# A change to a kernel

A Trainium2 kernel in Tile. Each change is traced through the code before it is run; then its result is given, and at the end why.

## The inputs

From the reference program:

~~~python
D_MODEL = 1024
BATCH = 1
SEQ = 256
DEPTH = 2
N_MIXERS = 2
CONV_WIDTH = 3
ATTN_GROUPS = ((128, 1), (512, 4), (2048, 16))
N_GROUPS = len(ATTN_GROUPS)
HEADS_PER_GROUP = 5
HEAD_DIM = 64
ATTN_WIDTH = N_GROUPS * HEADS_PER_GROUP * HEAD_DIM
ROPE_THETA = 10000.0
D_FF = 2816
N_EXPERTS = 8
TOP_K = 2
D_FF_EXPERT = 2816
RMS_EPS = 1e-6
N_EVEN = (DEPTH + 1) // 2
N_ODD = DEPTH // 2
kernel_name = "hybrid_conv_dilated_attn_moe_adaln"
_drawn_inputs = setup_inputs
def setup_inputs(seed: int = 0) -> dict:
    key = jax.random.key(seed)
    ks = jax.random.split(key, 20)
    D, F, FE, E = D_MODEL, D_FF, D_FF_EXPERT, N_EXPERTS
    def w(k, shape, fan_in, scale=1.0):
        return jax.random.normal(k, shape, jnp.float32) * (scale * fan_in ** -0.5)
    offsets = jax.random.randint(ks[2], (BATCH, 1), 0, 1024, dtype=jnp.int32)
    return {
        "x": jax.random.normal(ks[0], (BATCH, SEQ, D), jnp.float32),
        "c": jax.random.normal(ks[1], (BATCH, D), jnp.float32),
        "positions": offsets + jnp.arange(SEQ, dtype=jnp.int32)[None, :],
        "mod_w": w(ks[3], (DEPTH, 2, D, 3 * D), D, 0.5),
        "mod_b": 0.02 * jax.random.normal(ks[4], (DEPTH, 2, 3 * D), jnp.float32),
        "norm_g": 1.0 + 0.05 * jax.random.normal(ks[5], (DEPTH, 2, D), jnp.float32),
        "conv_w_in": w(ks[6], (N_EVEN, D, 3 * D), D),
        "conv_w": w(ks[7], (N_EVEN, CONV_WIDTH, D), CONV_WIDTH),
        "conv_w_out": w(ks[8], (N_EVEN, D, D), D),
        "ffn_w_gate": w(ks[9], (N_EVEN, D, F), D),
        "ffn_w_up": w(ks[10], (N_EVEN, D, F), D),
        "ffn_w_down": w(ks[11], (N_EVEN, F, D), F),
        "attn_w_qkv": w(ks[12], (N_ODD, D, 3 * ATTN_WIDTH), D),
        "attn_w_o": w(ks[13], (N_ODD, ATTN_WIDTH, D), ATTN_WIDTH),
        "router_w": w(ks[14], (N_ODD, D, E), D),
        "moe_w_gate": w(ks[15], (N_ODD, E, D, FE), D),
        "moe_w_up": w(ks[16], (N_ODD, E, D, FE), D),
        "moe_w_down": w(ks[17], (N_ODD, E, FE, D), FE),
        "final_g": 1.0 + 0.05 * jax.random.normal(ks[18], (D,), jnp.float32),
    }
def setup_inputs(seed=0):
    import zlib
    import numpy as np
    out = dict(_drawn_inputs(seed))
    spreads = {}
    factors = {}
    for name, (base, spread) in spreads.items():
        noise = np.random.default_rng([zlib.crc32(name.encode()), seed]).standard_normal(out[name].shape)
        drawn = base * np.exp(spread * noise) if base else spread * noise
        out[name] = __import__('jax').numpy.asarray(drawn.astype(out[name].dtype))
    for name, factor in factors.items():
        out[name] = (out[name] * factor).astype(out[name].dtype)
    return out
~~~

## The kernel

This version passes the check below. Parts that the changes do not touch are left out, as marked.

~~~python
from collections import deque
from contextlib import ExitStack
import numpy as np
import concourse.bass as bass
import concourse.tile as tile
from concourse import mybir
from concourse._compat import with_exitstack
F32 = mybir.dt.float32
F32R = mybir.dt.float32r
BF16 = mybir.dt.bfloat16
I32 = mybir.dt.int32
AF = mybir.ActivationFunctionType
OP = mybir.AluOpType
AX = mybir.AxisListType
P = 128
D = 1024
S = 256
NT = S // P
KT = D // P
FF = 2816
NE = 8
NH = 15
HPG = 5
HD = 64
AW = NH * HD
EPS = 1e-6
PIECES = [(c, min(512, FF - c)) for c in range(0, FF, 512)]
LAST = [(0, 512, [(k, min(4, 22 - k)) for k in range(0, 22, 4)]),
        (512, 256, [(0, 8), (8, 8), (16, 6)]),
        (768, 256, [(0, 8), (8, 8), (16, 4), (20, 2)])]
MAGIC = 12582912.0
BIG = 1.0e30
N_RAW = 5
N_SPLIT = 3
def turn_pieces():
    whole = int("28BE60DB9391054A7F09D5F47D4D377036D8A5664F10E4107F9458EAF7AEF158", 16)
    bits = [(whole >> (256 - 2 - 12 * (j + 1))) & 0xFFF for j in range(4)]
    return [float(np.float32(b * 2.0 ** (-2 - 12 * (j + 1)))) for j, b in enumerate(bits)]
@with_exitstack
def trunk_kernel(ctx: ExitStack, tc: tile.TileContext, a, out):
    nc = tc.nc
    ve, sc, pe, gp = nc.vector, nc.scalar, nc.tensor, nc.gpsimd
    cst = ctx.enter_context(tc.tile_pool(name="cst", bufs=1))
    pers = ctx.enter_context(tc.tile_pool(name="pers", bufs=1))
    ring = ctx.enter_context(tc.tile_pool(name="ring", bufs=2 * N_SPLIT))
    psum = ctx.enter_context(tc.tile_pool(name="psum", bufs=1, space=bass.MemoryType.PSUM))
    ctx.enter_context(tc.manual_schedule())
    def f32(ap):
        return ap.bitcast(F32)
    def mm_tile():
        return psum.tile([P, 1024], F32, name="mm", tag="mm", bufs=3)
    def tp_tile():
        return psum.tile([P, 512], F32, name="tp", tag="tp", bufs=2)
    def mm(o, l, r, start, stop):
        pe.matmul(o, l, r, start=start, stop=stop, skip_group_check=True)
    conv = ExitStack()
    early = conv.enter_context(tc.tile_pool(name="conv", bufs=1))
    cin = cst.tile([P, KT], F32, name="cin")
    nc.sync.dma_start(cin, a["c"].rearrange("b (p k) -> (b p) k", p=P))
    x = pers.tile([P, NT, D], F32, name="x")
    x_in = a["x"].rearrange("b (i p) d -> p (b i) d", p=P)
    cw_rows = cst.tile([24, P], F32, name="cw_rows")
    pos_i = cst.tile([P, NT], I32, name="pos_i")
    inv_f = cst.tile([P, 32], F32, name="inv_f")
    dif = cst.tile([P, P], F32, name="dif")
    gp.iota(dif, pattern=[[1, P]], base=0, channel_multiplier=-1, allow_small_or_imprecise_dtypes=True)
    ones = cst.tile([P, P], F32, name="ones")
    gp.memset(ones, 1.0)
    eps = cst.tile([P, 1], F32, name="eps")
    gp.memset(eps, 4 * EPS)
    ident = cst.tile([P, P], F32, name="ident")
    ve.tensor_scalar(ident, dif, 0.0, None, op0=OP.is_equal)
    csil = cst.tile([P, KT], F32, name="csil")
    sc.activation(csil, cin, AF.Silu)
    cb = early.tile([P, KT, 32], F32, name="cb")
    ve.tensor_copy(cb, csil[:, :, None].to_broadcast([P, KT, 32]))
    pick = [early.tile([P, P], F32, name=f"pick{n}") for n in range(2)]
    for n in range(2):
        gp.memset(pick[n], 0.0)
        for r in (64 * n, 64 * n + 32):
            gp.memset(pick[n][r:r + 1], 1.0)
    warm = cst.tile([P, 1], F32, name="warm")
    sc.activation(warm, eps, AF.Sqrt)
    class Unit:
        def __init__(self, half):
            self.half = half
            self.tiles = []
        def at(self, c0, cw, n=P):
            h, c0 = divmod(c0, self.half)
            assert c0 + cw <= self.half
            return tuple(t[:n, c0:c0 + cw] for t in self.tiles[h])
    class Stream:
        def __init__(self):
            self.items = deque()
            self.ready = deque()
            self.held = deque()
            self.slots = deque()
            for n in range(N_RAW):
                self.add_slot(f"raw{n}", lambda n=n: ring.tile([P, 2048], F32, name="raw", tag=f"raw{n}", bufs=1))
            self.late = deque()
            self.wait = False
        def add_slot(self, tag, make, once=False):
            self.slots.append((tag, make, once))
        def add_w(self, load, half, parts):
            self.items.append(("w", load, (half, parts)))
        def add_m(self, load, use):
            self.items.append(("m", load, use))
        def add_p(self, load, use):
            self.items.append(("p", load, use))
        def add_stop(self):
            self.items.append(("stop", None, None))
        def go(self):
            assert self.items[0][0] == "stop"
            self.items.popleft()
        def step(self, lo=True):
            kind, load, more = self.items.popleft()
            tag, make, once = self.slots.popleft()
            if not once:
                self.add_slot(tag, make)
            while any(callable(u) and u.tag == tag for u in self.ready):
                self.use_next()
            raw = make()
            load(raw)
            if kind == "m":
                self.late += more(raw)
                if lo:
                    self.finish()
                return
            if kind == "p":
                def use():
                    more(raw)
                use.tag = tag
                self.ready.append(use)
                return
            half, parts = more
            u = Unit(half)
            self.ready.append(u)
            for n, c0, c1 in parts:
                hi = ring.tile([P, 1024], F32R, name="whi", tag="whi")
                lo_ = ring.tile([P, 1024], F32R, name="wlo", tag="wlo")
                u.tiles.append((hi, lo_))
                sc.activation(hi[:n, :c1 - c0], raw[:n, c0:c1], AF.Copy)
                self.late.append(lambda lo_=lo_[:n, :c1 - c0], raw=raw[:n, c0:c1], hi=hi[:n, :c1 - c0]:
                                 ve.tensor_sub(lo_, raw, f32(hi)))
            if lo and not self.wait:
                self.finish()
        def finish(self, most=99):
            while self.late and most > 0:
                most -= 1
                self.late.popleft()()
        def use_next(self):
            for n, u in enumerate(self.ready):
                if callable(u):
                    del self.ready[n]
                    u()
                    return
        def room(self):
            if not self.items or self.items[0][0] == "stop":
                return False
            kind, _, more = self.items[0]
            n = len(more[1]) if kind == "w" else 0 if kind == "p" else 2
            return n + sum(len(u.tiles) for q in (self.ready, self.held) for u in q if not callable(u)) <= 2 * N_SPLIT
        def topup(self, most=99):
            n = len(self.ready)
            while self.room() and len(self.ready) - n < most:
                self.step()
        def get(self, most=99):
            while True:
                while not self.ready:
                    self.step()
                u = self.ready.popleft()
                if not callable(u):
                    break
                u()
            self.held.append(u)
            self.topup(most)
            return u
        def done(self, most=99):
            self.held.popleft()
            self.topup(most)
    st = Stream()
    def add_unit(w, k0, nk, c0, cw):
        def load(raw):
            nc.sync.dma_start(raw[:, :nk * cw].rearrange("p (k n) -> p k n", k=nk),
                              w[k0 * P:(k0 + nk) * P, c0:c0 + cw].rearrange("(k p) n -> p k n", p=P))
        n = nk * cw
        half = n // 2 if n > 1024 else n
        st.add_w(load, half, [(P, c, c + half) for c in range(0, n, half)])
    def add_row(acc, w, k):
        ve.scalar_tensor_tensor(acc, w, csil[:, k:k + 1], acc, op0=OP.mult, op1=OP.add)
    class Mod:
        def __init__(self, n):
            self.l, self.j = divmod(n, 2)
            self.w = a["mod_w"][self.l, self.j].rearrange("(p k) n -> p k n", p=P)
            self.b = a["mod_b"][self.l, self.j]
        def start_pe(self, pool, cols, dma=gp):
            self.acc = pool.tile([P, 512], F32, name="macc", bufs=2)
            self.summed = False
            gp.memset(self.acc, 0.0)
            for n, c0 in enumerate(cols):
                dma.dma_start(self.acc[64 * n:64 * n + 1], self.b[c0:c0 + 512].rearrange("(o n) -> o n", o=1))
        def add_pe(self, cols, q):
            def load(raw):
                for n, c0 in enumerate(cols):
                    nc.sync.dma_start(raw.rearrange("p (k s n) -> p k s n", k=2, s=2)[:, :, n, :],
                                      self.w[:, 2 * q:2 * q + 2, c0:c0 + 512])
            def use(raw):
                if q == 0:
                    self.sums = tp_tile()
                r = raw.rearrange("p (k s n) -> p k s n", k=2, s=2)
                for kk in range(2):
                    for n in range(2):
                        g = 32 * (2 * n + kk)
                        mm(self.sums[g:g + 32], cb[:, 2 * q + kk], r[:, kk, n], q == 0, q == 3)
                if q == 3:
                    ve.tensor_add(self.acc, self.acc, self.sums)
                    self.summed = True
            st.add_p(load, use)
        def start_ab(self):
            self.acc_ab = pers.tile([P, 2, 2, 512], F32, name="acc_ab")
            gp.memset(self.acc_ab, 0.0)
            for n in range(2):
                gp.dma_start(self.acc_ab[0:1, :, n], self.b[n * D:(n + 1) * D].rearrange("(o h n) -> o h n", o=1, h=2))
        def start_rows(self, dma=gp):
            self.A, self.B = (lambda t: (t[:, 0], t[:, 1]))(pers.tile([P, 2, D], F32, name="rows"))
            dma.dma_start(self.A[0:1], a["norm_g"][self.l, self.j].rearrange("(o n) -> o n", o=1))
            self.gb = pers.tile([P, D], F32, name="gb")
            gp.partition_broadcast(self.gb, self.A[0:1], channels=P)
        def start_g(self):
            self.acc_g = pers.tile([P, D], F32, name="acc_g")
            gp.memset(self.acc_g, 0.0)
            gp.dma_start(self.acc_g[0:1], self.b[2 * D:3 * D].rearrange("(o n) -> o n", o=1))
        def add_ab(self, h, q):
            def load(raw):
                for s in range(2):
                    c0 = s * D + h * 512
                    nc.sync.dma_start(raw.rearrange("p (k s n) -> p k s n", k=2, s=2)[:, :, s, :],
                                      self.w[:, 2 * q:2 * q + 2, c0:c0 + 512])
            def use(raw):
                r = raw.rearrange("p (k s n) -> p k s n", k=2, s=2)
                return [lambda kk=kk: add_row(self.acc_ab[:, h], r[:, kk], 2 * q + kk) for kk in range(2)]
            st.add_m(load, use)
        def add_g(self, q):
            def load(raw):
                nc.sync.dma_start(raw.rearrange("p (k n) -> p k n", k=2),
                                  self.w[:, 2 * q:2 * q + 2, 2 * D:3 * D])
            def use(raw):
                r = raw.rearrange("p (k n) -> p k n", k=2)
                return [lambda kk=kk: add_row(self.acc_g, r[:, kk], 2 * q + kk) for kk in range(2)]
            st.add_m(load, use)
        summed = False
        def rows_ab(self, h):
            c = slice(h * 512, h * 512 + 512)
            p1, p0 = tp_tile(), tp_tile()
            if self.summed:
                mm(p1, pick[1], self.acc, True, True)
                mm(p0, pick[0], self.acc, True, True)
            else:
                mm(p1, ones, self.acc_ab[:, h, 1], True, True)
                mm(p0, ones, self.acc_ab[:, h, 0], True, True)
            sc.activation(self.B[:, c], p0, AF.Copy)
            ve.scalar_tensor_tensor(self.A[:, c], p1, 1.0, self.gb[:, c], op0=OP.add, op1=OP.mult)
            self.summed = False
        def rows_g(self, hs=(0, 1)):
            if hs[0] == 0:
                self.G = pers.tile([P, D], F32, name="rowG")
            for h in hs:
                c = slice(h * 512, h * 512 + 512)
                p0 = tp_tile()
                mm(p0, ones, self.acc_g[:, c], True, True)
                sc.activation(self.G[:, c], p0, AF.Copy)
    mods = [Mod(s) for s in range(4)]
    def plan(units, extra):
        n, m, k = len(units), len(extra), 0
        for i, u in enumerate(units):
            u()
            while k < m and k * n < (i + 1) * m:
                extra[k]()
                k += 1
    def unit(*args):
        return lambda: add_unit(*args)
    def mod_ab(n, hs):
        return [lambda h=h, q=q: mods[n].add_ab(h, q) for h in hs for q in range(4)]
    def mod_g(n):
        return [lambda q=q: mods[n].add_g(q) for q in range(4)]
    w_in, w_out = a["conv_w_in"][0], a["conv_w_out"][0]
    COLS = (D, 2 * D, 0)
    def mod_pe(n, *cols):
        return [lambda q=q: mods[n].add_pe(cols, q) for q in range(4)]
    def in_order(*units):
        for u in units:
            u()
    def in_unit(n, kh, col):
        return unit(w_in, 4 * kh, 4, COLS[n] + 512 * col, 512)
# ... lines 295 to 298 left out
    ws = [in_unit(n, 1, 0) for n in range(3)] + [in_unit(n, kh, 1) for n in range(3) for kh in range(2)]
    more = mod_ab(1, (0,)) + mod_g(0)
    for w in ws:
        in_order(w, *more[:1])
        more = more[1:]
    for q in range(4):
        add_unit(w_out, 2 * q, 2, 0, D)
    def swiglu_units(wg, wu):
        us = []
        for c0, cw in PIECES:
            for w in (wg, wu):
                nk = 2048 // cw
                us += [unit(w, k0, nk, c0, cw) for k0 in range(0, KT, nk)]
        return us
    def ffn_order(us):
        return [us[0], us[2], us[1], us[3]] + us[4:]
    def down_units(wd):
        return [unit(wd, 2 * q, 2, 0, D) for q in range(FF // 256)]
# ... lines 317 to 325 left out
    QKV = [(AW, 512), (AW + 512, 448), (0, 512), (512, 448), (2 * AW, 512), (2 * AW + 512, 448)]
# ... lines 327 to 331 left out
    in_order(*os[:2], *late_g[:2], os[2])
    def load_last(raw):
        nc.sync.dma_start(raw[:, :D], w_o[6 * P:7 * P, :])
        nc.sync.dma_start(raw[:HD, D:], w_o[7 * P:AW, :])
    st.add_w(load_last, D, [(P, 0, D), (HD, D, 2 * D)])
    in_order(*late_g[2:])
    for e in range(NE):
        units = swiglu_units(a["moe_w_gate"][0, e], a["moe_w_up"][0, e])
        if e < NE - 1:
            units += down_units(a["moe_w_down"][0, e])
        else:
            units += [unit(a["moe_w_down"][0, e], k, nk, c0, cw) for c0, cw, ks in LAST for k, nk in ks]
        for u in units:
            u()
    ss = {}
    def square_sum(i, h):
        if h == 0:
            ss[i] = pers.tile([P, 2], F32, name="ss", bufs=4)
        scr = pers.tile([P, 512], F32, name="scr", tag="rtmp", bufs=2)
        sc.activation(scr, x[:, i, h * 512:h * 512 + 512], AF.Square, accum_out=ss[i][:, h:h + 1])
    def rstd_of(i):
        v = pers.tile([P, 1], F32, name="var", bufs=2)
        ve.tensor_scalar(v, ss[i][:, 0:1], ss[i][:, 1:2], 1.0 / D, op0=OP.add, op1=OP.mult)
        r = pers.tile([P, 1], F32, name="rms", bufs=2)
        sc.activation(r, v, AF.Sqrt, bias=eps, scale=4.0)
        ve.tensor_scalar(v, v, EPS, -4.0, op0=OP.add, op1=OP.mult)
        ve.reciprocal(r, r)
        t = pers.tile([P, 1], F32, name="nwt", bufs=2)
        ve.scalar_tensor_tensor(t, r, v, r, op0=OP.mult, op1=OP.mult)
        y = pers.tile([P, 1], F32, name="rstd", bufs=4)
        ve.scalar_tensor_tensor(y, t, 3.0, r, op0=OP.add, op1=OP.mult)
        return y
    def modulated(i, rstd, mod, hs, h=None):
        if h is None:
            h = pers.tile([P, D], F32, name="h", tag="h", bufs=2)
        c = slice(hs[0] * 512, hs[-1] * 512 + 512)
        ve.scalar_tensor_tensor(h[:, c], x[:, i, c], rstd, mod.A[:, c], op0=OP.mult, op1=OP.mult)
        ve.tensor_add(h[:, c], h[:, c], mod.B[:, c])
        return h
    def split_to(hi, lo, src):
        sc.activation(hi, src, AF.Copy)
        ve.tensor_sub(lo, src, f32(hi))
    def transposed(h, i, q, hT):
        p = tp_tile().rearrange("p (k t) -> p k t", k=4)
        for k in range(4):
            pe.transpose(p[:, k], h[:, (4 * q + k) * P:(4 * q + k + 1) * P], ident)
        split_to(hT[0][:, 4 * q:4 * q + 4, i * P:(i + 1) * P], hT[1][:, 4 * q:4 * q + 4, i * P:(i + 1) * P], p)
    def new_hT():
        return (pers.tile([P, KT, S], F32R, name="hTh"), pers.tile([P, KT, S], F32R, name="hTl"))
    def residual(i, h, po, mod, squares=True):
        c = slice(h * 512, h * 512 + 512)
        tmp = pers.tile([P, 512], F32, name="rtmp", tag="rtmp", bufs=2)
        ve.tensor_mul(tmp, po, mod.G[:, c])
        ve.tensor_add(x[:, i, c], x[:, i, c], tmp)
        if squares:
            square_sum(i, h)
    def wide(po, u, xT, k0, nk, cw, first, last):
        for kk in range(nk):
            k = k0 + kk
            for f in range(cw // P):
                o = po[:, f * S:(f + 1) * S]
                hi, lo = u.at(kk * cw + f * P, P)
                mm(o, hi, xT[0][:, k], first and kk == 0 and f % 2 == 0, False)
                mm(o, hi, xT[1][:, k], False, False)
                mm(o, lo, xT[0][:, k], False, last and kk == nk - 1)
    def rows(po, u, xs, first, last, cols=(0, 512)):
        n = len(xs)
        for kk, (xh, xl) in enumerate(xs):
            r = xh.shape[0]
            for c0 in cols:
                wh, wl = u.at(kk * D + c0, 512, r)
                o = po[c0 // 512]
                mm(o, xh, wh, first and kk == 0, False)
                mm(o, xh, wl, False, False)
                mm(o, xl, wh, False, last and kk == n - 1)
    def out_proj(n_units, act, after, ahead, mid, tail=N_SPLIT, start=None, each=lambda q: None, between=None):
        first, second, both = mm_tile(), mm_tile(), mm_tile()
        po = [[both[:, :512], first[:, :512]], [second[:, :512], both[:, 512:]]]
        for q in range(0, n_units - tail, 2):
            us = [st.get() for _ in range(min(2, n_units - tail - q))]
            for i in range(NT):
                if q == 0 and i == 1 and between is not None:
                    between()
                for n, u in enumerate(us):
                    rows(po[i], u, act(q + n, i), q + n == 0, False)
                    if i == NT - 1:
                        if start is not None and q + n == n_units - tail - 1:
                            start()
                        st.done()
# ... lines 421 to 423 left out
        for h in range(2):
            for u, q in zip(us, qs):
                rows(po[0], u, act(q, 0), q == 0, q == n_units - 1, (512 * h,))
            after(0, h, po[0][h])
        for h in range(2):
            for n, (u, q) in enumerate(zip(us, qs)):
                mid(h, n)
                rows(po[1], u, act(q, 1), q == 0, q == n_units - 1, (512 * h,))
                if h == 1:
                    st.done(ahead[n] if n < len(ahead) else 0)
            after(1, h, po[1][h])
    def transition(mod_prev, mod, hs=(0, 1), rs=None):
        nxt = {}
        def after(i, h, po):
            residual(i, h, po, mod_prev)
            if h == 0:
                return
            r = rstd_of(i)
            if rs is not None:
                rs[i] = r
            nxt[i] = modulated(i, r, mod, hs)
        return nxt, after
    cosw = cst.tile([P, NT, 64], F32, name="cosw")
    sinw = cst.tile([P, NT, 32], F32, name="sinw")
    order = (0, 2, 1)
    masks = [cst.tile([P, 3, (i + 1) * P], BF16, name=f"mk{i}") for i in range(NT)]
    def make_angles():
        def whole(o, i_):
            ve.tensor_scalar(o, i_, MAGIC, None, op0=OP.add)
            ve.tensor_scalar(o, o, -MAGIC, None, op0=OP.add)
        n = NT * 32
        room = pers.tile([P, 16, n], F32, name="angle", tag="rtmp", bufs=2)
        tmp, rnd, hi, lo = room[:, 0:7], room[:, 7:14], room[:, 14], room[:, 15]
        ang, t1, t2 = (rnd[:, k] for k in range(3))
        posf = cst.tile([P, NT], F32, name="posf")
# ... lines 459 to 463 left out
        ve.tensor_sub(hi, t1, t2)
        ve.tensor_sub(lo, ang, hi)
        yield
        pieces = turn_pieces()
        for k, (src, piece) in enumerate([(hi, c) for c in pieces] + [(lo, c) for c in pieces[:3]]):
            ve.tensor_scalar(tmp[:, k], src, piece, None, op0=OP.mult)
        whole(rnd, tmp)
        ve.tensor_sub(tmp, tmp, rnd)
        yield
        turn, quarter = hi, lo
        ve.tensor_reduce(turn, tmp.rearrange("p k n -> p n k"), axis=AX.X, op=OP.add)
        whole(t2, turn)
# ... lines 476 to 485 left out
    def make_masks():
        for i in range(NT):
            n = (i + 1) * P
            tmp = pers.tile([P, 2, n], I32, name="mdif", tag="rtmp", bufs=2)
            di, dm = tmp[:, 0], tmp[:, 1]
            gp.iota(di, pattern=[[-1, n]], base=i * P, channel_multiplier=1)
            tmp = pers.tile([P, 4, n], F32, name="mask", tag="h", bufs=2)
# ... lines 493 to 501 left out
    rw = cst.tile([P, KT, NE], F32, name="rw")
    col_a = cst.tile([P, KT], F32, name="col_a")
    shift = cst.tile([P, NE], F32, name="shift")
    tri = cst.tile([P, NE, NE], F32, name="tri")
    upper = cst.tile([P, P], BF16, name="upper")
    ones_b = cst.tile([P, P], BF16, name="ones_b")
    slot = None
    def make_routing():
        nonlocal slot
        nc.sync.dma_start(rw, a["router_w"][0].rearrange("(k p) e -> p k e", p=P))
        gp.iota(tri, pattern=[[1, NE], [-1, NE]], base=0, channel_multiplier=0, allow_small_or_imprecise_dtypes=True)
        ve.tensor_scalar(tri, tri, 0.0, None, op0=OP.is_gt)
        ve.tensor_scalar(upper, dif, 0.0, None, op0=OP.is_gt)
        ve.memset(ones_b, 1.0)
        slot = cst.tile([P, P], F32, name="slot", tag="dif")
        gp.iota(slot, pattern=[[1, P]], base=1, channel_multiplier=0, allow_small_or_imprecise_dtypes=True)
    pool = early
    m0 = mods[0]
    st.step()
    for i in range(NT):
        nc.sync.dma_start(x[:, i], x_in[:, i])
    m0.start_pe(pool, (0, D), nc.sync)
    m0.start_rows(nc.sync)
    st.step()
    for i in range(NT):
        for h in range(2):
            square_sum(i, h)
    rs = [rstd_of(i) for i in range(NT)]
    st.step()
    st.step()
    while st.ready:
        st.use_next()
    m0.rows_ab(0)
    m0.start_pe(pool, (512, D + 512))
    hT = new_hT()
    st.step(lo=False)
    h0 = [modulated(i, rs[i], m0, (0,)) for i in range(NT)]
    st.finish()
    st.step(lo=False)
    for i in range(NT):
        transposed(h0[i], i, 0, hT)
# ... lines 543 to 546 left out
    zT = (pool.tile([P, KT, S], F32R, name="zh"), pool.tile([P, KT, S], F32R, name="zl"))
    def conv_uc(cp, up):
        cs = pool.tile([P, 4, S], F32, name="cs", tag="cz")
        sc.activation(cs, cp.rearrange("p (f t) -> p f t", f=4), AF.Copy)
        v = pool.tile([P, 4, S + 2], F32, name="v")
        gp.memset(v[:, :, 0:2], 0.0)
        ve.tensor_mul(v[:, :, 2:], up.rearrange("p (f t) -> p f t", f=4), cs)
        return v
    def conv_sum(pc, v):
        t = pool.tile([P, 4, S], F32, name="tap")
        for f in range(4):
            sc.activation(t[:, f], v[:, f, 0:S], AF.Copy, scale=cwt[:, pc * 4 + f:pc * 4 + f + 1])
        for f in range(4):
            for w in (1, 2):
                j = w * 8 + pc * 4 + f
                ve.scalar_tensor_tensor(t[:, f], v[:, f, w:w + S], cwt[:, j:j + 1], t[:, f], op0=OP.mult, op1=OP.add)
        return t
    def conv_b(pc, bp, t):
        z = pool.tile([P, 4, S], F32, name="z", tag="cz")
        for f in (0, 2):
            fs = slice(f, f + 2)
            ve.tensor_mul(z[:, fs], bp.rearrange("p (f t) -> p f t", f=4)[:, fs], t[:, fs])
            sc.activation(zT[0][:, pc * 4 + f:pc * 4 + f + 2], z[:, fs], AF.Copy)
        for f in (0, 2):
            fs = slice(f, f + 2)
            ks = slice(pc * 4 + f, pc * 4 + f + 2)
            ve.tensor_sub(zT[1][:, ks], z[:, fs], f32(zT[0][:, ks]))
    ps = [mm_tile() for _ in range(3)]
    for n in range(3):
        u = st.get()
        if n == 2:
            m0.rows_ab(1)
            m0.start_g()
        wide(ps[n], u, hT, 0, 4, 512, True, False)
        if n == 2:
            for i in range(NT):
                modulated(i, rs[i], m0, (1,), h0[i])
        st.done()
    st.go()
    st.step(lo=False)
    for i in range(NT):
        transposed(h0[i], i, 1, hT)
# ... lines 589 to 591 left out
    cwt = cst.tile([P, 24], F32, name="cwt")
# ... lines 593 to 595 left out
    for n in range(3):
        u = st.get()
        wide(ps[n], u, hT, 4, 4, 512, False, True)
        if n == 1:
            v = conv_uc(ps[0], ps[1])
# ... lines 601 to 606 left out
    for n in range(3):
        for kh in range(2):
# ... lines 609 to 611 left out
            wide(ps[n], u, hT, 4 * kh, 4, 512, kh == 0, kh == 1)
            if kh == 1 and n == 1:
                v = conv_uc(ps[0], ps[1])
            if kh == 1 and n == 2:
                conv_b(1, ps[2], t)
            st.done()
            if kh == 1 and n == 1:
                t = conv_sum(1, v)
    rs = {}
    nxt, after = transition(m0, mods[1], (0,), rs)
    hT = new_hT()
    def start():
        mods[1].start_pe(pool, (512, D + 512))
        m0.rows_g()
        mods[1].start_g()
# ... lines 627 to 640 left out
    with tc.tile_pool(name="ffn", bufs=1) as pool:
        acts = (pool.tile([P, FF // P, S], F32R, name="ah"), pool.tile([P, FF // P, S], F32R, name="al"))
        hooks = {9: lambda: mods[1].rows_g((0,)), 10: lambda: (mods[1].rows_g((1,)), mods[2].start_g()),
                 0: make_routing}
        side = deque([make_masks(), make_angles()])
        idx = 0
        for n, (c0, cw) in enumerate(PIECES):
            nk = 2048 // cw
            pair = [mm_tile() for _ in range(2)]
            turns = [(w, k0) for w in range(2) for k0 in range(0, KT, nk)]
            for w, k0 in ffn_order(turns) if n == 0 else turns:
                u = st.get()
                if idx == 1:
# ... lines 654 to 657 left out
                if idx in hooks:
                    hooks[idx]()
                elif side and idx > 3 and next(side[0], side) is side:
                    side.popleft()
                idx += 1
            w = cw // P * S
            sg = pers.tile([P, 1024], F32, name="sgh", tag="h", bufs=2)
# ... lines 665 to 668 left out
        def after(i, h, po):
            if (i, h) == (1, 0):
                def later():
                    residual(1, 0, po, mods[1], False)
                put_off.append(later)
                return
            residual(i, h, po, mods[1])
            if (i, h) == (0, 1):
                r = rstd_of(0)
                nxt[0] = modulated(0, r, mods[2], (0,))
                modulated(0, r, mods[2], (1,), nxt[0])
        def mid(h, n):
            if (h, n) == (1, 1):
                st.step(lo=False)
                transposed(nxt[0], 0, 0, hT)
                put_off.pop()()
            if (h, n) == (1, 2):
                transposed(nxt[0], 0, 1, hT)
                square_sum(1, 0)
                st.step(lo=False)
                st.finish(2)
        def each(q):
            if q < 2:
                mods[2].rows_ab(q)
            if q == 1:
                mods[3].start_ab()
# ... lines 695 to 706 left out
    pool = attn.enter_context(tc.tile_pool(name="attn", bufs=1))
    if True:
        kT = pool.tile([P, 8, S], F32, name="kT")
        qT = pool.tile([P, 8, S], F32, name="qT")
        vv = pool.tile([P, NT, AW], F32, name="vv")
        oT = None
        pend = deque()
        def rope_post(po, i, cw, dst, b0):
            nh = cw // HD
            src = po[:, :cw].rearrange("p (h d) -> p h d", d=HD)
            r = pool.tile([P, 512], F32, name="rope", bufs=3)
            sign = -1.0 if dst is qT else 1.0
            r2 = pool.tile([P, 512], F32, name="rope2")
            rv = r[:, :cw].rearrange("p (h d) -> p h d", d=HD)
# ... lines 721 to 727 left out
            def later():
                p = tp_tile()
                nb = (cw + P - 1) // P
                for b in range(nb):
                    w = min(P, cw - b * P)
                    pe.transpose(p[:w, b * P:(b + 1) * P], r[:, b * P:b * P + w], ident)
                full = cw // P
                sc.activation(dst[:, b0:b0 + full, i * P:(i + 1) * P],
                              p[:, :full * P].rearrange("p (b t) -> p b t", t=P), AF.Copy, scale=sign)
                if full < nb:
                    sc.activation(dst[:HD, b0 + full, i * P:(i + 1) * P], p[:HD, full * P:(full + 1) * P], AF.Copy,
                                  scale=sign)
            pend.append(later)
        its = [(j, i) for j in range(HPG) for i in range(NT)]
        Ss, Ps, PTs = {}, {}, {}
        scale = HD ** -0.5
        def head(j, g):
            hd = order[g] * HPG + j
            return hd, slice(HD * (hd % 2), HD * (hd % 2) + HD)
        def scores(it):
# ... lines 748 to 750 left out
            for g in range(3):
                hd, rs_ = head(j, g)
                mm(pv[:, g, :n], qT[rs_, hd // 2, i * P:(i + 1) * P], kT[rs_, hd // 2, :n], True, True)
            s = pool.tile([P, 3, S], F32, name="s", bufs=3)
            mx = pool.tile([P, 1], F32, name="mx", bufs=3)
            den = pool.tile([P, 1], F32, name="den", bufs=3)
# ... lines 757 to 759 left out
        def expo(it):
            n = (it[1] + 1) * P
            s, mx, den = Ss[it]
            sc.activation(s[:, :, :n], s[:, :, :n], AF.Exp, bias=mx, scale=-1.0, accum_out=den)
        def norm(it):
            n = (it[1] + 1) * P
            s, mx, den = Ss[it]
            ve.reciprocal(den, den)
            ve.tensor_scalar(s[:, :, :n], s[:, :, :n], den, None, op0=OP.mult)
        def probs(it):
            s = Ss.pop(it)[0]
            n = it[1] + 1
            p = mm_tile()[:, :768].rearrange("p (g t) -> p g t", g=6)
            for g in range(3):
                for b in range(n):
                    pe.transpose(p[:, g * n + b], s[:, g, b * P:(b + 1) * P], ident)
            Ps[it] = p
        def probs_out(it):
            n = it[1] + 1
            pt = pers.tile([P, 6, P], F32, name="pt", tag="h", bufs=2)
            sc.activation(pt[:, :3 * n], Ps.pop(it)[:, :3 * n], AF.Copy)
            PTs[it] = pt
# ... lines 782 to 799 left out
        for n, (c0, cw) in enumerate(QKV):
# ... lines 801 to 809 left out
            def part(i, kh, u):
                for kk in range(4):
                    k = 4 * kh + kk
                    ts = slice(i * P, (i + 1) * P)
                    wh, wl = u.at(kk * cw, cw)
                    o = pos[i][:, :cw]
                    mm(o, hT[0][:, k, ts], wh, k == 0, False)
                    mm(o, hT[0][:, k, ts], wl, False, False)
                    mm(o, hT[1][:, k, ts], wh, False, k == KT - 1)
            def post(i):
                while len(pend) > (1 if n < 4 else 0):
                    pend.popleft()()
                if n < 4:
                    rope_post(pos[i], i, cw, kT if n < 2 else qT, 4 * (n % 2))
                else:
                    sc.activation(vv[:, i, (n - 4) * 512:(n - 4) * 512 + cw], pos[i][:, :cw], AF.Copy)
            if n == 0:
# ... lines 827 to 836 left out
                post(1)
            else:
                for kh in range(2):
                    u = st.get()
                    if n == len(QKV) - 1 and kh == 1:
                        scores(its[0])
                        expo(its[0])
                        norm(its[0])
                    for i in range(NT):
                        part(i, kh, u)
                        if kh == 1:
                            post(i)
                    st.done(0 if n == len(QKV) - 1 and kh == 1 else 99)
        def router_scale(q):
            p = tp_tile().rearrange("p (k t) -> p k t", k=4)
            for k in range(4):
                pe.transpose(p[:, k], mods[3].A[:, (4 * q + k) * P:(4 * q + k + 1) * P], ident)
            sc.activation(col_a[:, 4 * q:4 * q + 4], p[:, :, 0], AF.Copy)
            p = tp_tile().rearrange("p (k t) -> p k t", k=4)
            for k in range(4):
                pe.transpose(p[:, k], mods[3].B[:, (4 * q + k) * P:(4 * q + k + 1) * P], ident)
            bT.append(pool.tile([P, 4, P], F32, name="bT", tag="rope", bufs=3))
            sc.activation(bT[q], p, AF.Copy)
        def router_shift():
            lp = tp_tile()
            for k in range(KT):
                mm(lp[:, :NE], bT[k // 4][:, k % 4], rw[:, k], k == 0, k == KT - 1)
            ve.tensor_copy(shift, lp[:, :NE])
            ve.tensor_mul(rw, rw, col_a[:, :, None].to_broadcast([P, KT, NE]))
        bT = []
        N = len(its)
        oT = new_hT()
        def turn(n):
# ... lines 870 to 880 left out
            if n in (7, 9):
                st.step(lo=False)
            if 7 <= n < 11:
                st.finish(1)
# ... lines 885 to 888 left out
            if n == 10:
                st.add_slot("acc_ab", lambda: pers.tile([P, 2048], F32, name="raw", tag="acc_ab"))
# ... lines 891 to 896 left out
        def attn_act(q, i):
            r = []
            for k in (2 * q, 2 * q + 1):
                m = P if k < 7 else HD
                r.append((oT[0][:m, k, i * P:(i + 1) * P], oT[1][:m, k, i * P:(i + 1) * P]))
            return r
    moe = hT32 = lg = pairs = sel = gates = px = None
    def attention_end():
# ... lines 905 to 907 left out
        moe = ctx.enter_context(tc.tile_pool(name="moe", bufs=1))
        early_raw = moe.tile([P, 3, 2048], F32, name="early_raw", tag="acts")
        for n in range(3):
            st.add_slot(f"early{n}", lambda n=n: early_raw[:, n], once=True)
        hT32 = moe.tile([P, KT, S], F32, name="hT32", tag="xgl")
        lg = moe.tile([P, NT, NE], F32, name="lg")
        pairs = moe.tile([P, NT, 2, NE, NE], F32, name="pairs", tag="xgh")
        sel = moe.tile([P, NT, NE], BF16, name="sel")
        gates = moe.tile([P, NT, NE], F32, name="gates")
        px = moe.tile([P, NT, NE], F32, name="px")
    def router(i, q, lp):
        for k in range(4 * q, 4 * q + 4):
            mm(lp[:, :NE], hT32[:, k, i * P:(i + 1) * P], rw[:, k], k == 0, k == KT - 1)
    def for_router(i, q):
        p = tp_tile().rearrange("p (k t) -> p k t", k=4)
        for k in range(4):
            pe.transpose(p[:, k], x[:, i, (4 * q + k) * P:(4 * q + k + 1) * P], ident)
        sc.activation(hT32[:, 4 * q:4 * q + 4, i * P:(i + 1) * P], p, AF.Copy)
    def choose(i, lp):
# ... lines 927 to 935 left out
        rank = moe.tile([P, NE], F32, name="rank", bufs=2)
        ve.tensor_reduce(rank, gt, axis=AX.X, op=OP.add)
        ve.tensor_scalar(sel[:, i], rank, 1.5, None, op0=OP.is_lt)
    def place():
        pp = tp_tile()
        for i in range(NT):
            o = pp[:, i * NE:(i + 1) * NE]
            mm(o, upper, sel[:, i], i == 0, i == 0)
            for b in range(i):
                mm(o, ones_b, sel[:, b], False, b == i - 1)
        for i in range(NT):
            ve.scalar_tensor_tensor(px[:, i], pp[:, i * NE:(i + 1) * NE], 1.0, sel[:, i], op0=OP.add, op1=OP.mult)
    def weigh(i):
        mx = moe.tile([P, 1], F32, name="rmx", bufs=2)
        ve.tensor_reduce(mx, lg[:, i], axis=AX.X, op=OP.max, negate=True)
        ex = moe.tile([P, NE], F32, name="rex", bufs=2)
        sc.activation(ex, lg[:, i], AF.Exp, bias=mx)
        den = moe.tile([P, 1], F32, name="rden", bufs=2)
        ve.scalar_tensor_tensor(gates[:, i], ex, 1.0, sel[:, i], op0=OP.mult, op1=OP.mult, accum_out=den)
        ve.reciprocal(den, den)
        ve.tensor_scalar(gates[:, i], gates[:, i], den, None, op0=OP.mult)
    xg, Gs, GTs = {}, {}, {}
    def one_hot(pr):
        G = pers.tile([P, NT, 2, P], F32R, name="G", tag="gb")
        for i in range(NT):
            for b in range(2):
                e = 2 * pr + b
                ve.tensor_scalar(G[:, i, b], slot, px[:, i, e:e + 1], None, op0=OP.is_equal)
        Gs[pr] = G
    def gather(pr, part):
        if part == 0:
            xg[pr] = (moe.tile([P, KT, S], F32R, name="xgh"), moe.tile([P, KT, S], F32R, name="xgl", tag="xgl"))
        which, q = divmod(part, 2)
        src = (hh, hl)[which]
        G = Gs[pr]
        p = mm_tile()
        for k in range(4):
            o = p[:, k * S:(k + 1) * S]
            for i in range(NT):
                mm(o, src[:, i, (4 * q + k) * P:(4 * q + k + 1) * P], G[:, i].rearrange("p b n -> p (b n)"),
                   i == 0 and k % 2 == 0, i == NT - 1)
        dst = xg[pr][which][:, 4 * q:4 * q + 4].rearrange("p k t -> p (k t)")
        if part in (0, 1) or (pr, part) == (0, 2):
            sc.activation(dst, p, AF.Copy)
        else:
            ve.tensor_copy(dst, p)
    def gather_t(pr):
        G = Gs[pr]
        GT = moe.tile([P, 2, S], F32R, name="GT", bufs=2)
        p = tp_tile()
        for b in range(2):
            for i in range(NT):
                pe.transpose(p[:, b * S + i * P:b * S + (i + 1) * P], f32(G[:, i, b]), ident)
        sc.activation(GT.rearrange("p b t -> p (b t)"), p, AF.Copy)
        GTs[pr] = GT
    def finish_expert(e, po, hs=(0, 1), tiles=[]):
        if hs[0] == 0:
            tiles[:] = (pers.tile([P, D], F32R, name="oh", tag="acc_g"),
                        pers.tile([P, D], F32R, name="ol", tag="rtmp", bufs=2),
                        pers.tile([P, D], F32, name="og", tag="h", bufs=2))
# ... lines 996 to 1003 left out
        def back(i, h):
            l = GTs[e // 2][:, e % 2, i * P:(i + 1) * P]
            p = tp_tile()
            c = slice(h * 512, h * 512 + 512)
            mm(p, l, oh[:, c], True, False)
            mm(p, l, ol[:, c], False, True)
            ve.scalar_tensor_tensor(x[:, i, c], p, gates[:, i, e:e + 1], x[:, i, c], op0=OP.mult, op1=OP.add)
        return [lambda i=i, h=h: back(i, h) for h in hs for i in range(NT)]
    def overflow():
        wg, wu, wd = a["moe_w_gate"][0], a["moe_w_up"][0], a["moe_w_down"][0]
        ov = pers.tile([P, 1536], F32, name="ov", tag="rows")
        gov = moe.tile([P, NT, NE], F32, name="gov")
# ... lines 1016 to 1018 left out
        for i in range(NT):
            hs = pers.tile([P, D], F32, name="ovs", tag="acc_g")
# ... lines 1021 to 1027 left out
            for e in range(NE):
                for f0 in range(0, FF, 256):
                    for n, w in enumerate((wg, wu)):
                        for k in range(0, KT, 2):
                            wt = pers.tile([P, 2, 256], F32, name="ovw", tag="rtmp", bufs=2)
# ... lines 1033 to 1043 left out
                    for f in range(2):
                        r0 = f0 + f * P
                        for h in range(2):
                            wt = pers.tile([P, 512], F32, name="ovd", tag="rtmp", bufs=2)
                            nc.sync.dma_start(wt, wd[e, r0:r0 + P, h * 512:h * 512 + 512])
                            mm(po[:, h * 512:h * 512 + 512], sT[:, f], wt, r0 == 0, r0 + P == FF)
                for h in range(2):
                    c = slice(h * 512, h * 512 + 512)
                    og = pers.tile([P, 512], F32, name="ovo", tag="rtmp", bufs=2)
# ... lines 1053 to 1056 left out
    def after(i, h, po):
        nonlocal hh, hl
        if (i, h) == (1, 0):
            for_router(0, 1)
        elif (i, h) == (1, 1):
            hh = pers.tile([P, NT, D], F32R, name="hh", tag="hTh")
            hl = pers.tile([P, NT, D], F32R, name="hl", tag="hTl")
            sc.activation(hh[:, 0], nxt[0], AF.Copy)
        residual(i, h, po, mods[2])
        if (i, h) == (0, 1):
            rs[0] = rstd_of(0)
    def mid(h, n):
# ... lines 1069 to 1074 left out
        elif (h, n) == (1, 2):
            nxt[0] = pers.tile([P, D], F32, name="h", tag="h", bufs=2)
# ... lines 1077 to 1080 left out
    A, B = mods[3].A, mods[3].B
    def each(q):
        for _ in range(2):
            st.step()
    out_proj(4, attn_act, after, (), mid, each=each, between=attention_end)
    lp = tp_tile()
    router(1, 0, lp)
    for_router(1, 1)
    router(1, 1, lp)
    ve.tensor_sub(hl[:, 0], nxt[0], f32(hh[:, 0]))
    rs[1] = rstd_of(1)
    nxt[1] = pers.tile([P, D], F32, name="h", tag="h", bufs=2)
    ve.scalar_tensor_tensor(nxt[1], x[:, 1], rs[1], A, op0=OP.mult, op1=OP.mult)
    choose(1, lp)
    ve.tensor_add(nxt[1], nxt[1], B)
    st.add_slot("rows", lambda: pers.tile([P, 2048], F32, name="raw", tag="rows"))
    st.step(lo=False)
    sc.activation(hh[:, 1], nxt[1], AF.Copy)
    place()
    one_hot(0)
    ve.tensor_sub(hl[:, 1], nxt[1], f32(hh[:, 1]))
    st.finish()
    gather(0, 0)
    gather(0, 2)
    most = moe.tile([P, 1], F32, name="most")
    over = moe.tile([P, 1], I32, name="over")
    def rest():
        gather(0, 1)
        gather(0, 3)
    def for_output():
        mods[3].rows_g()
        gather_t(0)
        for i in range(NT):
            weigh(i)
        cnt = tp_tile()
        for i in range(NT):
            mm(cnt[:, :NE], ones_b, sel[:, i], i == 0, i == NT - 1)
        ve.tensor_reduce(most, cnt[:, :NE], axis=AX.X, op=OP.max)
        ve.tensor_scalar(over, most, P + 0.5, None, op0=OP.is_gt)
    def start_fg():
        nonlocal fg
        fg = pers.tile([P, D], F32, name="fg", tag="gb")
        gp.dma_start(fg[0:1], a["final_g"].rearrange("(o n) -> o n", o=1))
        gp.partition_broadcast(fg, fg[0:1], channels=P)
    acts = fg = None
    due = deque([(1, rest), (24, for_output)])
    used = 0
    def soon(n, fn):
        due.append((used + n, fn))
    def used_one():
        nonlocal used
        st.done(99 if used else 0)
        used += 1
        for _ in range(len(due)):
            when, fn = due.popleft()
            if when <= used:
                fn()
            else:
                due.append((when, fn))
    for e in range(NE):
        if e == NE - 2:
            start_fg()
        pr, b = divmod(e, 2)
        xh, xl = xg[pr]
        bs = slice(b * P, (b + 1) * P)
        for n, (c0, cw) in enumerate(PIECES):
            po = mm_tile()
            nk = 2048 // cw
            for w in range(2):
                for k0 in range(0, KT, nk):
                    quiet = e == NE - 1 and n == 3 and w == 0 and k0 == 0
                    u = st.get(0 if quiet else 99 if used else 1)
                    for kk in range(nk):
                        k = k0 + kk
                        wh, wl = u.at(kk * cw, cw)
                        o = po[:, w * 512:w * 512 + cw]
                        mm(o, xh[:, k, bs], wh, k == 0, False)
                        mm(o, xh[:, k, bs], wl, False, False)
                        mm(o, xl[:, k, bs], wh, False, k == KT - 1)
                    if quiet:
                        flag = nc.values_load(over[0:1, 0:1], min_val=0, max_val=1)
                        with tc.If(flag > 0):
                            overflow()
                    used_one()
            act = pers.tile([P, 512], F32, name="act", tag="h", bufs=2)
            sc.activation(act[:, :cw], po[:, :cw], AF.Silu)
            ve.tensor_mul(act[:, :cw], act[:, :cw], po[:, 512:512 + cw])
            def later(act=act, c0=c0, cw=cw):
                nonlocal acts
                p = tp_tile()
                nf = cw // P
                for f in range(nf):
                    pe.transpose(p[:, f * P:(f + 1) * P], act[:, f * P:(f + 1) * P], ident)
                if acts is None:
                    acts = moe.tile([P, 2, FF], F32R, name="acts")
                split_to(acts[:, 0, c0:c0 + cw], acts[:, 1, c0:c0 + cw], p[:, :cw])
            soon(4 if e == 0 and n == 0 else 2, later)
        if b == 1 and e < NE - 1:
            one_hot(pr + 1)
        def act_e(k):
            return acts[:, 0, k * P:(k + 1) * P], acts[:, 1, k * P:(k + 1) * P]
        if e == NE - 1:
            break
        po = mm_tile()
        for q in range(FF // 256):
            u = st.get()
            rows((po[:, :512], po[:, 512:]), u, [act_e(2 * q), act_e(2 * q + 1)], q == 0, q == FF // 256 - 1)
            used_one()
            if b == 1:
                if 2 <= q < 6:
                    gather(pr + 1, q - 2)
                elif q == 6:
                    gather_t(pr + 1)
        for n, fn in enumerate(finish_expert(e, po)):
            soon(3 + n, fn)
    sums = moe.tile([P, NT, len(LAST)], F32, name="sums")
    y = moe.tile([P, NT, D], F32, name="y", tag="xgl")
    og = pers.tile([P, D], F32, name="og", tag="h", bufs=2)
    cols = [slice(c0, c0 + cw) for c0, cw, _ in LAST]
    pos = []
    def gated(n):
        ve.tensor_mul(og[:, cols[n]], pos[n], mods[3].G[:, cols[n]])
    def last_back(n, i):
        c = cols[n]
        p = tp_tile()[:, :c.stop - c.start]
        mm(p, f32(GTs[NE // 2 - 1][:, 1, i * P:(i + 1) * P]), og[:, c], True, True)
        ve.scalar_tensor_tensor(x[:, i, c], p, gates[:, i, NE - 1:NE], x[:, i, c], op0=OP.mult, op1=OP.add)
    def last_sum(n, i):
        c = cols[n]
        scr = pers.tile([P, 512], F32, name="scr", tag="rtmp", bufs=2)
        sc.activation(scr[:, :c.stop - c.start], x[:, i, c], AF.Square, accum_out=sums[:, i, n:n + 1])
    def times_fg(n, i):
        ve.tensor_mul(y[:, i, cols[n]], x[:, i, cols[n]], fg[:, cols[n]])
    between = {(0, 4): ([(setattr, st, "wait", True)], [(setattr, st, "wait", False)]),
               (0, 5): ([(gated, 0), (st.finish,)], []),
               (1, 0): ([(last_back, 0, 0), (sc.activation, warm, eps, AF.Sqrt)], [(last_sum, 0, 0)]),
               (1, 1): ([(last_back, 0, 1)], [(last_sum, 0, 1)]),
               (1, 2): ([(gated, 1)], [(times_fg, 0, 0)]),
               (2, 0): ([], [(last_back, 1, 0), (last_sum, 1, 0), (times_fg, 0, 1)]),
               (2, 1): ([], [(last_back, 1, 1), (last_sum, 1, 1), (times_fg, 1, 0)]),
               (2, 2): ([], [(times_fg, 1, 1)])}
    for n, (c0, cw, ks) in enumerate(LAST):
        pos.append(mm_tile()[:, :cw])
        for m, (k0, nk) in enumerate(ks):
            u = st.get()
# ... lines 1226 to 1242 left out
    v = moe.tile([P, NT], F32, name="v")
    r = moe.tile([P, NT], F32, name="r")
    t = moe.tile([P, NT], F32, name="t")
# ... lines 1246 to 1260 left out
_INS = ["x", "c", "positions", "mod_w", "mod_b", "norm_g", "conv_w_in", "conv_w", "conv_w_out", "ffn_w_gate",
        "ffn_w_up", "ffn_w_down", "attn_w_qkv", "attn_w_o", "router_w", "moe_w_gate", "moe_w_up", "moe_w_down",
        "final_g"]
def build(arrays):
    import concourse.bacc as bacc
    nc = bacc.Bacc("TRN2", target_bir_lowering=False, num_devices=1)
    args = {}
    for name, arr in arrays.items():
        args[name] = nc.dram_tensor(f"in_{name}_dram", arr.shape, mybir.dt.from_np(arr.dtype),
                                    kind="ExternalInput").ap()
    out = nc.dram_tensor("out_0_dram", (1, S, D), F32, kind="ExternalOutput").ap()
    with tile.TileContext(nc) as tc:
        trunk_kernel(tc, args, out)
    return nc
def kernel(**inputs):
    from concourse.bass_utils import run_bass_kernel_spmd
    arrays = {name: np.ascontiguousarray(inputs[name]) for name in _INS}
    freq = 10000.0 ** (-np.arange(0, HD, 2) / HD)
    arrays["inv_freq"] = np.ascontiguousarray(np.broadcast_to(freq.astype(np.float32), (P, HD // 2)))
    nc = build(arrays)
    r = run_bass_kernel_spmd(nc, [{f"in_{n}_dram": v for n, v in arrays.items()}], core_ids=[0])
    return r.results[0]["out_0_dram"]
~~~

## The check

Each version is built for the chip and then run in the instruction-level simulator with its race detector on. The run must end, and the outputs must be finite and agree with the reference within bounds. A version can fail by a data race, a semaphore race, a deadlock, NaN or inf, wrong values, a read of memory that it has not written, or a refusal by the build. The simulator fills memory that was never written with NaN and refuses most reads of bytes that still belong to an earlier tile. Tile gives a tile its slot at its first write; tiles of one tag take their slots in the order in which the code first writes them, while other ready work may be reordered; a deadlock over slots is found when the kernel is built.

## Change 1, to the kernel above

~~~diff
--- before.py
+++ after.py
@@ -98,9 +98,12 @@
             for n in range(N_RAW):
                 self.add_slot(f"raw{n}", lambda n=n: ring.tile([P, 2048], F32, name="raw", tag=f"raw{n}", bufs=1))
             self.late = deque()
+            self.loaded = deque()
             self.wait = False
         def add_slot(self, tag, make, once=False):
             self.slots.append((tag, make, once))
+        def drop_slot(self, tag):
+            self.slots = deque(s for s in self.slots if s[0] != tag)
         def add_w(self, load, half, parts):
             self.items.append(("w", load, (half, parts)))
         def add_m(self, load, use):
@@ -112,7 +115,7 @@
         def go(self):
             assert self.items[0][0] == "stop"
             self.items.popleft()
-        def step(self, lo=True):
+        def load(self):
             kind, load, more = self.items.popleft()
             tag, make, once = self.slots.popleft()
             if not once:
@@ -121,6 +124,11 @@
                 self.use_next()
             raw = make()
             load(raw)
+            self.loaded.append((kind, more, tag, raw))
+        def step(self, lo=True):
+            if not self.loaded:
+                self.load()
+            kind, more, tag, raw = self.loaded.popleft()
             if kind == "m":
                 self.late += more(raw)
                 if lo:
@@ -155,9 +163,9 @@
                     u()
                     return
         def room(self):
-            if not self.items or self.items[0][0] == "stop":
+            if not self.loaded and (not self.items or self.items[0][0] == "stop"):
                 return False
-            kind, _, more = self.items[0]
+            kind, more = self.loaded[0][:2] if self.loaded else self.items[0][::2]
             n = len(more[1]) if kind == "w" else 0 if kind == "p" else 2
             return n + sum(len(u.tiles) for q in (self.ready, self.held) for u in q if not callable(u)) <= 2 * N_SPLIT
         def topup(self, most=99):
@@ -1150,6 +1158,10 @@
                 for k0 in range(0, KT, nk):
                     quiet = e == NE - 1 and n == 3 and w == 0 and k0 == 0
                     u = st.get(0 if quiet else 99 if used else 1)
+                    if quiet:
+                        st.drop_slot("rows")
+                        for _ in range(4):
+                            st.load()
                     for kk in range(nk):
                         k = k0 + kk
                         wh, wl = u.at(kk * cw, cw)
~~~

### Trace

1. The diff, hunk by hunk.
 - `Stream.__init__` gains the deque `self.loaded`. The new `drop_slot(tag)` filters `self.slots`.
 - `step` is split. `load` pops an item and a slot, makes the raw tile, issues the DMA and appends `(kind, more, tag, raw)`. `step` calls it only if `loaded` is empty, then pops that record.
 - `room` looks at `loaded[0][:2]` or at `items[0][::2]`.
 - In the expert loop, at `quiet` (e = 7, n = 3, first unit), slot "rows" is dropped and four loads are issued after `st.get(0)`, before that unit's matmuls and before `tc.If`.
 - Tags touched: raw0..raw4, acc_ab, rows. No PSUM bank or shape changes.

2. Names and tuples. Items are `(kind, load, more)`, so `[::2]` gives `(kind, more)`. A loaded record starts with `(kind, more, ...)`, so `[:2]` gives the same pair. For "w", `more` is `(half, parts)` and `len(more[1])` still counts parts. In `load`, the local name `load` shadows nothing used there, because the method is reached through `self.load`. In `step`, `tag` and `raw` come from the record; the "p" branch reads both and the late lambdas read `raw`. Closed.

3. Behaviour away from `quiet`. With `loaded` empty, `step` runs pop item, pop slot, re-add slot, `use_next` while a callable holds the tag, make, DMA, then split. That is the old order exactly. `load` ignores "stop", as the old `step` did, and `room` still tests stop when `loaded` is empty. No earlier kernel part changes.

4. State at `quiet`. PIECES has five pieces of 512 and one of 256. A 512 piece gives nk = 4, two units per matrix, four in all. The 256 piece gives nk = 8, two units in all. That is 22 units for the expert, and `quiet` is index 12. Each has 2048 columns in two parts. `room` allows six tiles, hence three units. After the previous `done(99)`, ready holds units 12, 13 and 14. `get(0)` moves 12 to held and steps nothing. The four loads therefore take 15, 16, 17 and 18. All are "w" items, and 19 to 21 and the LAST units remain, so `items` cannot run out.

5. Could a load overwrite a raw tile whose split has not been written? Each step for 12, 13 and 14 emitted `sc.activation(hi...)`, and since `wait` is False it ran `self.finish()`, which emitted the `tensor_sub`. `late` is therefore empty, and every earlier raw has all its readers in the program. Each tag has one buffer, so the new tile's DMA waits for those readers. Four loads take the front four of six slots, four distinct tags. Closed.

6. Could the sync queue block for ever on those waits? Unit 14's `whi`/`wlo` need slots of unit 11 (six buffers, two per unit). Unit 11's matmuls were written before its `done`. Nothing the four DMAs need lies after them. The flag read `nc.values_load(over...)` comes later and depends on `ve.tensor_scalar(over, most, ...)`, emitted at used ≥ 24, long before e = 7. No cycle is found.

7. Does `overflow` take a tag that holds a loaded, unread raw? The printed allocations are `ov` with tag="rows", `ovs` with tag="acc_g", `ovw`, `ovd` and `ovo` with tag="rtmp", and `gov` in moe. The prefetched tags are among raw0..raw4 and acc_ab. "acc_g" and "acc_ab" are different tags, and "rtmp" is not in the slot list. Had "rows" remained, `ov` could have waited for a raw whose readers come after the If: a cycle. `drop_slot("rows")` runs before the first load, so none of the four can take it. Parts of `overflow` are left out (1016-1018, 1021-1027, 1033-1043, 1053-1056); nothing printed names a stream tag there.

8. Was the last raw in "rows" finished when the slot was dropped? Its split was emitted in its own step, by step 5. `ov` then takes the slot after those reads, and no later tile of tag "rows" is printed. The slot was appended with `once` False, so one entry carries that tag; the filter removes it. The `early` slots were once-only and are used up by now.

9. Loads in flight across the If. The four DMAs write raws before the branch, and the ACT and DVE splits read them after it. The dependence is through the tile, so the first split waits on its DMA's completion. The Trainium skill says that data has landed only when the full increment of 16 arrives; here the semaphores are generated from tile history. The body's own DMAs write rtmp, never these raws. Whether the branch synchronises its edges does not matter for the bytes, since no printed access inside the body touches the four tiles.

10. Draining. `used_one` at `quiet` calls `done(99)`: held becomes empty, ready has 13 and 14, and `room` sees loaded[0] with two parts, 2 + 4 = 6, so one step. It splits unit 15 from its record without a DMA. Unit 16 follows at the next use, then 17 and 18. At unit 19, `loaded` is empty and `load` runs normally. FIFO order of both deques keeps weights matched to k0 and c0: 12, 13, 14, 15, and so on. No unit is skipped or repeated.

11. The tail with six slots. At `(0, 4)` `wait` becomes True for a short span and `(0, 5)` calls `st.finish`. A deferred `tensor_sub` would be overtaken only if its tag came round, needing six further loads. The room limit of six tiles allows only a few units there, even with single-part units. `loaded` is empty by then. Units like (16, 6) by 256 have 1536 columns in halves of 768, unchanged.

12. Neighbours and space. Only sync DMAs move earlier; no compute instruction is added. No pool tag is new, so SBUF does not grow. The DMAs are HWDGE float32 copies of 128 partitions, the same descriptors as before. Nothing new touches PSUM.

13. Weighing. No certain fault was found. The riskiest new access is the four raw DMAs left unread across the conditional block, beside `ov` in tag "rows". `st.drop_slot("rows")` before the loads closes it, together with the tile dependence from each raw to its split. What remains is the unprinted part of `overflow`. The forecast is a pass.

Verdict before the run: it passes the check (chance of passing: 85 in 100).

### Result

The version passed the check.

## Why change 1 passed

A near version deadlocked:

~~~text
DeadlockException: Deadlock detected!
Tile ov_10992 (needed by I-10991, BassTileConditionalBlock from kernel.py::1170) is waiting for a slot of tag 'rows' of pool 'pers' (bufs=1); all of that tag's slots are held by raw_10959.
If the tiles on a line above must be live at the same time, raise bufs= for their tag or give some of them another tag.
  line 1288, in kernel: nc = build(arrays)
  line 1280, in build: with tile.TileContext(nc) as tc:
~~~

From that version to this one:

~~~diff
--- before.py
+++ after.py
@@ -103,4 +103,6 @@
         def add_slot(self, tag, make, once=False):
             self.slots.append((tag, make, once))
+        def drop_slot(self, tag):
+            self.slots = deque(s for s in self.slots if s[0] != tag)
         def add_w(self, load, half, parts):
             self.items.append(("w", load, (half, parts)))
@@ -1157,6 +1159,8 @@
                     quiet = e == NE - 1 and n == 3 and w == 0 and k0 == 0
                     u = st.get(0 if quiet else 99 if used else 1)
-                    for _ in range(4 * quiet):
-                        st.load()
+                    if quiet:
+                        st.drop_slot("rows")
+                        for _ in range(4):
+                            st.load()
                     for kk in range(nk):
                         k = k0 + kk
~~~

The exposed place is the conditional block at `quiet`. Four raws are loaded before `tc.If(flag > 0)`, and their splits are written only by later `step` calls. Inside the block, `overflow` writes `ov` with `tag="rows"`, a tag that also served as a stream slot after `st.add_slot("rows", ...)`. `st.drop_slot("rows")` runs before the loop of `st.load()`, so the four raws take tags among raw0 to raw4 and acc_ab. The last raw in "rows" had been split in its own `step`, so `ov` waits only for readers already written.

The near version differs only in lacking the drop. Its message says `ov_10992`, needed by the conditional block, waits for tag 'rows' (bufs=1), held by `raw_10959`. That raw is likely one of the four loads: its readers come after the block, which is scheduled as one unit and cannot start without `ov`.

The rule comes from the message: with `bufs=1`, a raw still awaiting its readers beyond the block keeps the slot that the block needs. The near version failed at build, so nothing of it could reach a chip. Whether the simulated run took the overflow branch is not shown.

The trace in hindsight. The forecast was right. Step 7 decided it: `ov` shares tag "rows" with a stream slot, and the drop stands before the first load; the near version's message confirms the cycle it described. Steps 4, 5 and 10 recount correctly: 22 units, `quiet` at 12, three ready units, six remaining slots, and one split per `done` afterwards.



Step 7 left open whether unprinted lines of `overflow` name another stream tag; the clean build settles that no slot cycle arises there. The pass also settles step 6's doubt about the sync queue and step 11's about the tail, in the simulator only. Step 9's view of the taken branch rests partly on left-out lines and stays open: not run as far as shown.

To carry over. When loads are moved ahead of a conditional block while their readers stay behind it, compare the tags those loads can take with every tag first written inside the block, including a branch that is rarely taken. Where `tc.manual_schedule()` keeps those readers behind the block, as here, a shared tag with `bufs=1` must not be taken by any such load; taking it out of the rotation before the first one ensures that.
